# A change to a kernel

A Trainium2 kernel in raw Bass. Each change is traced through the code before it is run; then its result is given, and at the end why.

## The inputs

From the reference program:

~~~python
D_MODEL = 2048
BATCH = 1
SEQ = 256
DEPTH = 1
CHUNK = 64
HEAD_DIM = 64
N_HEADS_SWA = 16
N_KV_SWA = 4
N_HEADS_FOX = 16
WINDOW = 128
WINDOW_CHUNKS = WINDOW // CHUNK
Q_BLOCK = 128
ROPE_THETA = 10000.0
D_FF = 5632
CONV_W = 3
EPS = 1e-5
NEG_INF = -1e30
MIX_WIDTH = (N_HEADS_SWA + N_HEADS_FOX) * HEAD_DIM
SWA_Q = N_HEADS_SWA * HEAD_DIM
SWA_KV = N_KV_SWA * HEAD_DIM
FOX_W = N_HEADS_FOX * HEAD_DIM
IN_SPLITS = (SWA_Q, SWA_KV, SWA_KV, FOX_W, FOX_W, FOX_W, N_HEADS_FOX)
IN_WIDTH = SWA_Q + 2 * SWA_KV + 3 * FOX_W + N_HEADS_FOX
kernel_name = "hymba_swa_sink_fox_convffn"
_drawn_inputs = setup_inputs
def setup_inputs(seed: int = 0) -> dict:
    key = jax.random.key(seed)
    ks = jax.random.split(key, 14)
    f32 = jnp.float32
    x = jax.random.normal(ks[0], (BATCH, SEQ, D_MODEL), f32)
    norm_mix = 1.0 + 0.02 * jax.random.normal(ks[1], (DEPTH, D_MODEL), f32)
    w_in = jax.random.normal(ks[2], (DEPTH, D_MODEL, IN_WIDTH), f32) * D_MODEL ** -0.5
    sinks = 0.5 * jax.random.normal(ks[3], (DEPTH, N_HEADS_SWA), f32)
    b_f = jax.random.uniform(ks[4], (DEPTH, N_HEADS_FOX), f32, 1.0, 5.0)
    w_o = jax.random.normal(ks[5], (DEPTH, MIX_WIDTH, D_MODEL), f32) * MIX_WIDTH ** -0.5
    norm_ffn = 1.0 + 0.02 * jax.random.normal(ks[6], (DEPTH, D_MODEL), f32)
    w_up = jax.random.normal(ks[7], (DEPTH, D_MODEL, 2 * D_FF), f32) * D_MODEL ** -0.5
    conv_w = jax.random.normal(ks[8], (DEPTH, CONV_W, 2 * D_FF), f32) * CONV_W ** -0.5
    conv_b = 0.01 * jax.random.normal(ks[9], (DEPTH, 2 * D_FF), f32)
    w_down = jax.random.normal(ks[10], (DEPTH, D_FF, D_MODEL), f32) * D_FF ** -0.5
    norm_final = 1.0 + 0.02 * jax.random.normal(ks[11], (D_MODEL,), f32)
    return {"x": x, "norm_mix": norm_mix, "w_in": w_in, "sinks": sinks, "b_f": b_f,
            "w_o": w_o, "norm_ffn": norm_ffn, "w_up": w_up, "conv_w": conv_w,
            "conv_b": conv_b, "w_down": w_down, "norm_final": norm_final}
def setup_inputs(seed=0):
    import zlib
    import numpy as np
    out = dict(_drawn_inputs(seed))
    spreads = {}
    factors = {'norm_mix': 5.78, 'sinks': 8.0, 'norm_ffn': 3.85, 'conv_b': 8.0, 'norm_final': 2.909}
    for name, (base, spread) in spreads.items():
        noise = np.random.default_rng([zlib.crc32(name.encode()), seed]).standard_normal(out[name].shape)
        drawn = base * np.exp(spread * noise) if base else spread * noise
        out[name] = __import__('jax').numpy.asarray(drawn.astype(out[name].dtype))
    for name, factor in factors.items():
        out[name] = (out[name] * factor).astype(out[name].dtype)
    return out
~~~

## The kernel

This version passes the check below. Parts that the changes do not touch are left out, as marked.

~~~python
import numpy as np
import concourse.bass as bass
from concourse import mybir
from contextlib import ExitStack
F32 = mybir.dt.float32
R32 = mybir.dt.float32r
ALU = mybir.AluOpType
ACT = mybir.ActivationFunctionType
AX = mybir.AxisListType
P = 128
D = 2048
S = 256
KB = D // P
MT = S // P
HD = 64
NKV = 4
NH = 16
F = 5632
FB = F // P
EPS = 1e-5
QSCALE = HD ** -0.5
COL_QA, COL_KA, COL_VA = 0, 1024, 1280
# ... lines 23 to 29 stand in the diff
SLOT = 4 * VA_COLS
QUADS = 4
UP_STEPS = FB // 2
QUAD_STEPS = 8
UP_DVE_STEPS = 8
GROUPS = D // 512
DOWN_TILES = FB // 2
T_KA = 4
# ... lines 38 to 40 left out
PAIRS = KB // 2
# ... lines 42 to 46 left out
LAST = RING
# ... lines 48 to 50 left out
WO_LAST = [max(s for s, (g, _) in enumerate(WO_ORDER) if g == n) for n in range(GROUPS)]
WO_FIRST = [min(s for s, (g, _) in enumerate(WO_ORDER) if g == n) for n in range(GROUPS)]
# ... lines 53 to 56 left out
ACT_EXP = {15: 0, NEXT: 1}
DVE_NORM = {NEXT: 0, NEXT + 1: 1}
TURN_A = NEXT + 1
TURN = {NEXT + 2: 0, NEXT + 3: 1}
# ... lines 61 to 67 stand in the diff
    def loop(self, i, first, per):
        self.base, self.k = self.base + self.k - first * per, 0
        self.i, self.per = i, per
    def end(self, passes_end):
        assert self.k == self.per, f"steps per pass: {self.k}"
        self.base, self.k, self.i, self.per = self.base + passes_end * self.per, 0, 0, 0
    def done(self, ins):
        ins.then_inc(self.sem, 1)
        self.k += 1
    def wait(self):
        self.eng.wait_ge(self.sem, self.i * self.per + (self.base + self.k))
# ... lines 79 to 85 left out
def program(nc, x, norm_mix, w_in, sinks, b_f, w_o, norm_ffn, w_up, conv_w, conv_b, w_down, norm_final,
            ident_c, tri_c, mask_b_c, cos_c, sin_c, out):
    ctx = ExitStack()
    with ctx:
# ... lines 90 to 93 left out
        def sem(name):
            return ctx.enter_context(nc.semaphore(name))
        raw = sb("raw", [P, RING, SLOT])
        hi = sb("hi", [P, RING, SLOT], R32)
        lo = sb("lo", [P, RING, SLOT], R32)
        nat = sb("nat", [P, MT, D])
        act_at = sbuf.cursor
        act_split = sb("act_split", [P, 2, KB, S], R32)
        act_hi, act_lo = act_split[:, 0], act_split[:, 1]
        ident = sb("ident", [P, P])
# ... lines 104 to 130 left out
        nlf_hi = sb("nlf_hi", [P, MT, NH], R32)
        nlf_lo = sb("nlf_lo", [P, MT, NH], R32)
        nft = sb("nft", [NH, S])
        fcum = sb("fcum", [P, MT, NH])
# ... lines 135 to 139 left out
        bf_b = sb("bf_b", [P, NH])
# ... lines 141 to 145 left out
        tri = sb("tri", [P, S], R32)
        sbuf.cursor = key_bias_at
        key_bias = sb("key_bias", [P, NH, 384])
# ... lines 149 to 160 left out
        sbuf.cursor = act_at
        gfin = sb("gfin", [P, D])
        sq_out = sb("sq_out", [P, MT, 512])
        z_gain = sb("z_gain", [P, MT, 512])
# ... lines 165 to 171 stand in the diff
        up_banks = [[tr_ps[:, 0], tr_ps[:, 1]], [pj[:, 0], pj[:, 1]]]
        d_w = [sem(f"d_w{i}") for i in range(RING)]
        d_x = [sem(f"d_x{i}") for i in range(4)]
        d_bias = [sem(f"d_bias{i}") for i in range(4)]
# ... lines 176 to 181 stand in the diff
        half_s, kq_s, evac_d, evac_a = sem("half_s"), sem("kq_s"), sem("evac_d"), sem("evac_a")
        ones_s = sem("ones_s")
        rms1_root, rms1_done, diag_done, rms1_ps, r1b_done = (sem(n) for n in (
            "rms1_root", "rms1_done", "diag_done", "rms1_ps", "r1b_done"))
        f_abs, f_ln, nlf_s, fcum_ps, fcum_s, nft_ps, nft_s, nft_out, bias_s = (sem(n) for n in (
            "f_abs", "f_ln", "nlf_s", "fcum_ps", "fcum_s", "nft_ps", "nft_s", "nft_out",
            "bias_s"))
        tri_s, kta_s, swap_s, krope_s, nsink_s, quad_s, fq_s = (sem(n) for n in (
            "tri_s", "kta_s", "swap_s", "krope_s", "nsink_s", "quad_s", "fq_s"))
        va_s, never_s, sa_s, sf_s, maxa_s, expa_s, read_s, negmax_s, exp_s, proba_s, prob_s = (sem(n) for n in (
            "va_s", "never_s", "sa_s", "sf_s", "maxa_s", "expa_s", "read_s", "negmax_s", "exp_s", "proba_s", "prob_s"))
        pt_ps, pt_s, pv_s, mixhi_s, mixlo_s = (sem(n) for n in ("pt_ps", "pt_s", "pv_s", "mixhi_s", "mixlo_s"))
        y_s, yt_ps, yhi_s, ylo_s, ysq_s, y2_tot, y2_root, r2_s, diag2_s, r2_ps, r2b_s = (sem(n) for n in (
            "y_s", "yt_ps", "yhi_s", "ylo_s", "ysq_s", "y2_tot", "y2_root", "r2_s", "diag2_s", "r2_ps", "r2b_s"))
        pad_s, upr_s, u_s, c0_s, conv_s, silu_s, gated_s, ghi_s, glo_s = (sem(n) for n in (
            "pad_s", "upr_s", "u_s", "c0_s", "conv_s", "silu_s", "gated_s", "ghi_s", "glo_s"))
        z_s, zsq_s, z_tot, z_root, z_rms, fin_a, fin_d, part_s, last_s = (sem(n) for n in (
            "z_s", "zsq_s", "z_tot", "z_root", "z_rms", "fin_a", "fin_d", "part_s", "last_s"))
        nft_dram = nc.dram_tensor("nft_dram", (NH, S), F32).ap()
# ... lines 201 to 204 left out
        def narrow(t, slot):
            return t[:, slot, 0:TILE].rearrange("p (c n) -> p c n", c=4)
        def wide(t, slot):
            return t[:, slot, 0:TILE].rearrange("p (c n) -> p c n", c=2)
        def with_gates(t, slot):
            return t[:, slot].rearrange("p (c n) -> p c n", c=4)
        flat = prob[:]
        rows = flat[:, D:D + 5 * P].rearrange("p (j n) -> p j n", j=5)
# ... lines 213 to 217 left out
        sc_a = sc_ps[:].rearrange("p h (i n) -> p (h i) n", i=4)
# ... lines 219 to 230 left out
        g1 = cst[:, 0:KB]
        g2 = cst[:, KB:2 * KB]
        def tap(j, b, n=1):
            return cst[:, bass.ds(32 + 88 * j + b, n)]
        block = ctx.enter_context(nc.Block())
        @block.sync
        def _(sp):
            def load_x(c):
# ... lines 239 to 252 stand in the diff
                sp.wait_ge(lo_done, t - (RING - 1))
                sp.dma_start(dst, src).then_inc(d_w[slot], 16)
            def load_unit(t, w, col, kts=range(4)):
                for k, kt in enumerate(kts):
                    load(t + k, k, narrow(raw, k), w[kt][:, :, bass.ds(col, 256)])
            load_unit(T_KA, win, COL_KA, range(2))
            for dst, src in ((cos_t[:], cos_c), (sin_t[:], sin_c), (tri_f[:], tri_c), (mask_b[:], mask_b_c)):
                sp.dma_start(dst, src).then_inc(d_tab, 16)
            for k in range(2, 4):
                load(T_KA + k, k, narrow(raw, k), win[k][:, :, COL_KA:COL_KA + 256])
            with sp.Fori(0, QUADS) as j:
                for n, col in enumerate((COL_QA, COL_KF, COL_QF, COL_VF)):
                    load_unit(j * QUAD_TILES + (T_QUAD + 4 * n), win, j * 256 + col)
            for s, (n, pair) in enumerate(WO_ORDER):
                load(T_WO + s, s % RING, wide(raw, s % RING), wo[pair][:, :, n * 512:(n + 1) * 512])
            with sp.Fori(0, UP_STEPS) as i:
                load_unit(i * UP_TILES + T_UP, wup, i * 256)
                load_unit(i * UP_TILES + (T_UP + 4), wup, i * 256 + F)
            with sp.Fori(0, GROUPS // 2) as g:
                for k in range(2 * DOWN_TILES):
                    n, kt = divmod(k, DOWN_TILES)
                    load(g * (2 * DOWN_TILES) + (T_DOWN + k), k % RING, wide(raw, k % RING),
                         wdn[kt][:, :, bass.ds(g * 1024 + n * 512, 512)])
            for m in range(MT):
                for k in (1, 0, 2, 3):
                    if k == 0 and m == 1:
                        continue
                    if k == 0:
                        sp.wait_ge(fin_a, 1)
                    else:
                        sp.wait_ge(fin_d, 3 * m + k)
                    cols = slice(OUT_CUTS[k], OUT_CUTS[k + 1])
                    sp.dma_start(out[0, m * P:(m + 1) * P, cols], nat[:, m, cols]).then_inc(d_out, 16)
            sp.wait_ge(d_out, 128)
        @block.gpsimd
        def _(pool):
            pool.memset(ones[:], 1.0).then_inc(ones_s, 1)
            for j in range(3):
                pool.dma_start(rows[0:2 * FB, 1 + j], conv_w[0, j].rearrange("(b p) -> b p", p=P)).then_inc(d_cnv, 16)
            pool.dma_start(rows[0:2 * FB, 4], conv_b.rearrange("a (b p) -> (a b) p", p=P)).then_inc(d_cnv, 16)
            for dst, src in ((nsink[:, 0], sinks[0].partition_broadcast(P)), (nsink[:, 1], sinks[0].partition_broadcast(P)), (bf_b[:], b_f[0].partition_broadcast(P))):
                pool.dma_start(dst, src).then_inc(d_cst, 16)
            for c in range(4):
                pool.wait_ge(d_x[c], 32)
            pool.wait_ge(evac_a, 1)
            pool.wait_ge(va_s, 2)
            pool.wait_ge(nlf_s, 2)
            pool.wait_ge(fcum_s, 1)
# ... lines 301 to 306 left out
            pool.tensor_copy(fq[:], fcum[:, :, 0:4]).then_inc(fq_s, 1)
# ... lines 308 to 315 left out
            with pool.Fori(1, QUADS) as j:
                pool.wait_ge(mixlo_s, j * 2)
                copy_group_a(j)
                pool.tensor_copy(fq[:], fcum[:, :, bass.ds(j * 4, 4)]).then_inc(fq_s, 1)
            pool.wait_ge(mm_done, T_DOWN)
            pool.dma_start(gfin[:], norm_final.partition_broadcast(P)).then_inc(d_gf, 16)
# ... lines 322 to 344 stand in the diff
                    i = o ^ 32
                    ins = act.activation(swap[o:o + 32].rearrange("p a n -> p (a n)"), part[i:i + 32], ACT.Copy, scale=scale)
                ins.then_inc(swap_s, 1)
            def cross_half(pair, dst):
                act.activation(dst[:], pj[:, 2 * pair:2 * pair + 2, S:2 * S], ACT.Copy).then_inc(half_s, 1)
# ... lines 350 to 366 stand in the diff
                    act.wait_ge(rms1_done, 1)
                    act.wait_ge(mm_done, 4)
                    for m in range(MT):
                        ins = act.activation(va[:, 2 * m], pj[:, m, 0:256], ACT.Copy, scale=r1c[:, m:m + 1])
                    ins.then_inc(evac_a, 1)
                if s == 1:
# ... lines 373 to 391 stand in the diff
                    for i in range(8):
                        act.activation(prob_a[:, i], sc_a[:, i], ACT.Exp, bias=stat_a[:, 0, i:i + 1],
                                       accum_out=stat_a[:, 1, i:i + 1])
                    act.activation(stat_a[:, 3], stat_a[:, 2], ACT.Exp).then_inc(expa_s, 1)
                if s in ACT_EXP:
                    p = ACT_EXP[s]
                    act.wait_ge(negmax_s, q * 2 + (p + 1))
                    for t, (c0, c1) in enumerate(((0, 128), (128, 384))):
                        for h in range(2):
                            pr = prob_f[:, p, h, c0:c1]
                            ins = act.activation(pr, pr, ACT.Exp, bias=stat_f[:, p, 0, 2 * t + h:2 * t + h + 1],
                                                 accum_out=stat_f[:, p, 1, 2 * t + h:2 * t + h + 1])
                    ins.then_inc(exp_s, 1)
                if s == TURN_A:
                    act.wait_ge(pt_ps, q * 3 + 1)
                    act.activation(prob_t[:, 0:1024].rearrange("p (h n) -> p h n", h=2), tr_ps[:], ACT.Copy).then_inc(pt_s, 1)
                if s in TURN:
                    p = TURN[s]
                    act.wait_ge(pt_ps, q * 3 + (p + 2))
                    act.activation(turned_f[:, p], tr_ps[:, :, 0:384], ACT.Copy).then_inc(pt_s, 1)
                if s == EVACUATE:
                    for n, chunk in enumerate((0, 8)):
                        act.wait_ge(pv_s, q * 2 + (n + 1))
                        act.activation(mix_hi[:, bass.ds(q * 2 + chunk, 2), :].rearrange("p a n -> p (a n)"), tr_ps[:, n],
                                       ACT.Copy).then_inc(mixhi_s, 1)
            def quad(j, attend):
                for s in range(QUAD_TILES):
                    if s in (8, 12):
                        act.wait_ge(mm_done, j * QUAD_TILES + (T_QUAD + s))
# ... lines 421 to 426 left out
                    split_hi(j * QUAD_TILES + (T_QUAD + s + LEAD), (s + LEAD) % RING)
                    if s == 4:
                        act.wait_ge(mm_done, j * QUAD_TILES + (T_QUAD + 4))
# ... lines 430 to 439 left out
                    elif s == 2:
                        act.wait_ge(krope_s, 1)
                        for h in range(2):
                            for e in range(2):
# ... lines 444 to 449 stand in the diff
                        act.activation(cst[:, 2 * KB:384], tr_ps[:, 1, 128:480], ACT.Copy).then_inc(cst_c, 1)
                    elif s == 3:
                        act.activation(small[:, 24:25], eps, ACT.Exp)
                    attention(s, j)
                    if s == 15:
                        act.wait_ge(mm_done, j * QUAD_TILES + (T_QUAD + 16))
                        values(pj[:, 2], vf)
# ... lines 457 to 459 left out
            def y_squares(n):
                if n > 0:
                    act.wait_ge(ysq_s, MT * n)
                for m in range(MT):
                    act.wait_ge(y_s, 2 * n + m + 1)
                    act.activation(ysq[:, m], nat[:, m, n * 512:(n + 1) * 512], ACT.Square,
                                   accum_out=ss2[:, m, n:n + 1]).then_inc(ysq_s, 1)
            def y_hi(n):
                for b in range(4):
# ... lines 469 to 471 left out
                    act.activation(act_hi[:, k], yt_banks[b // 2][:, (b % 2) * S:(b % 2 + 1) * S], ACT.Copy,
                                   scale=g2[:, k:k + 1]).then_inc(yhi_s, 1)
            for s, (n, pair) in enumerate(WO_ORDER):
# ... lines 475 to 480 left out
            def up_step(i, first):
                for s in range(UP_TILES):
# ... lines 483 to 486 left out
                    if first and s == 1:
                        act.wait_ge(y2_tot, 1)
                        act.activation(root2, tot2, ACT.Sqrt, bias=eps, scale=1.0 / D).then_inc(y2_root, 1)
                    if first and s == 3:
                        act.wait_ge(r2_ps, 1)
                        act.activation(r2b[:], pj[:, 2, 0:S], ACT.Copy).then_inc(r2b_s, 1)
                    if s in (3, 7):
                        v = s // 4
                        act.wait_ge(mm_done, i * UP_TILES + (T_UP + s + 1))
                        for b in range(2):
                            act.activation(up_r[:, b], up_banks[v][b][:, S:2 * S], ACT.Copy).then_inc(upr_s, 1)
                        split_hi(i * UP_TILES + (T_UP + s + RING), s % RING)
                        for b in range(2):
                            act.wait_ge(u_s, i * 4 + (2 * v + b + 1))
                            act.activation(conv_o[:, v, b], ub[:, v, b, 2:S + 2], ACT.Identity,
                                           scale=tap(2, i * 2 + (b + v * FB)), bias=tap(3, i * 2 + (b + v * FB))).then_inc(c0_s, 1)
# ... lines 503 to 507 left out
                    if s == 7:
                        for b in range(2):
                            act.wait_ge(gated_s, i * 2 + (b + 1))
                            act.activation(g_hi[:, bass.ds(i * 2 + b, 1), :].rearrange("p a n -> p (a n)"), silu[:, b],
                                           ACT.Copy).then_inc(ghi_s, 1)
# ... lines 513 to 515 left out
            def squares(n):
                if n > 0:
                    act.wait_ge(zsq_s, n)
                for m in range(MT):
                    act.wait_ge(z_s, 2 * n + (m + 5))
                    ins = act.activation(sq_out[:, m], nat[:, m, n * 512:(n + 1) * 512], ACT.Square,
                                         accum_out=ss3[:, m, n:n + 1])
                ins.then_inc(zsq_s, 1)
            for t in range(GROUPS * DOWN_TILES):
                if t == 3:
                    act.activation(small[:, 24:25], eps, ACT.Sqrt)
                if 0 < t and T_DOWN + t + LEAD < T_END:
                    split_hi(T_DOWN + t + LEAD, (t + LEAD) % RING)
# ... lines 529 to 531 left out
            for m in range(MT):
                act.wait_ge(z_s, 2 * 3 + m + 5)
                act.activation(sq_out[:, m], nat[:, m, 3 * 512:D], ACT.Square, accum_out=ss3[:, m, 3:4]).then_inc(zsq_s, 1)
                act.wait_ge(zsq_s, 4 + m)
                act.activation(root3[:, m:m + 1], ss3[:, m, 3:4], ACT.Sqrt, bias=part3[:, m:m + 1],
                               scale=1.0 / D).then_inc(z_root, 1)
                act.wait_ge(z_rms, m + 4)
                act.activation(nat[:, m, 0:OUT_CUTS[1]], nat[:, m, 0:OUT_CUTS[1]], ACT.Copy,
                               scale=r3[:, m:m + 1]).then_inc(fin_a, 1)
            act.wait_ge(fin_a, 2)
            act.dma_start(out[0, P:2 * P, 0:OUT_CUTS[1]], nat[:, 1, 0:OUT_CUTS[1]]).then_inc(d_out, 16)
        @block.vector
        def _(dve):
# ... lines 545 to 574 stand in the diff
                dve.wait_ge(half_s, n)
                dve.tensor_tensor(dst[:], dst[:], pj[:, 2 * pair:2 * pair + 2, 0:S], ALU.add).then_inc(evac_d, 1)
                dve.wait_ge(evac_d, n)
            def rope(dst, scale):
                st.done(dve.scalar_tensor_tensor(rope_a[:], rope_a[:], scale,
# ... lines 580 to 583 left out
            for s in range(4):
                split_lo(T_KA + s + LEAD, (s + LEAD) % RING)
                if s == 1:
                    dve.wait_ge(evac_a, 1)
                    for m in range(MT):
                        st.done(dve.scalar_tensor_tensor(fg[:, 0, m], pj[:, m, 256:VA_COLS], r1c[:, m:m + 1],
                                                         bf_b[:], ALU.mult, ALU.add))
# ... lines 591 to 596 stand in the diff
                    st.wait()
# ... lines 598 to 604 stand in the diff
                    st.wait()
                if s == 3:
                    join_halves(1, rope_a, 1)
            def attention(s, q):
                if s == SOFTMAX:
# ... lines 610 to 616 left out
                    dve.tensor_tensor(stat_a[:, 2], stat_a[:, 0], nsv, ALU.subtract).then_inc(maxa_s, 1)
                for p in range(2) if s == SOFTMAX else ():
# ... lines 619 to 622 left out
                    for t, (c0, c1) in enumerate(((0, 128), (128, 384))):
# ... lines 624 to 641 left out
                if s in DVE_NORM:
# ... lines 643 to 646 left out
                    for t, (c0, c1) in enumerate(((0, 128), (128, 384))):
                        pr = prob_f[:, p, :, c0:c1]
# ... lines 649 to 651 left out
                if s == EVACUATE:
                    for n, chunk in enumerate((0, 8)):
                        dve.wait_ge(mixhi_s, q * 2 + (n + 1))
                        mh = mix_hi[:, bass.ds(q * 2 + chunk, 2), :].rearrange("p a n -> p (a n)").bitcast(F32)
                        dve.tensor_tensor(mix_lo[:, bass.ds(q * 2 + chunk, 2), :].rearrange("p a n -> p (a n)"), tr_ps[:, n], mh,
                                          ALU.subtract).then_inc(mixlo_s, 1)
            def quad(j, attend):
                for s in range(QUAD_TILES):
                    if s in (8, 12):
                        pair, dst, scale = (1, kf, 1.0) if s == 8 else (0, qf, QSCALE)
# ... lines 662 to 698 left out
            def y_lo(n):
                for b in range(4):
# ... lines 701 to 703 left out
                    dve.scalar_tensor_tensor(act_lo[:, k], yt_banks[b // 2][:, (b % 2) * S:(b % 2 + 1) * S],
                                             g2[:, k:k + 1], act_hi[:, k].bitcast(F32), ALU.mult,
                                             ALU.subtract).then_inc(ylo_s, 1)
            for s, (n, pair) in enumerate(WO_ORDER):
                split_lo(T_WO + s + LEAD, (s + LEAD) % RING)
                attention(s + NEXT, QUADS - 1)
                if s in WO_LAST:
                    dve.wait_ge(mm_done, T_WO + s + 1)
# ... lines 712 to 714 left out
            def up_step(i, first):
                if not first:
                    st.loop(i, 1, UP_DVE_STEPS)
                for s in range(UP_TILES):
# ... lines 719 to 724 left out
                    if first and s == 1:
# ... lines 726 to 730 left out
                        for m in range(MT):
                            dve.tensor_scalar(diag2[:, m], ident[:], r2c[:, m:m + 1], None, ALU.mult).then_inc(diag2_s, 1)
# ... lines 733 to 770 left out
            def make_z(n, tiles):
                bank = sc_ps if n % 2 == 0 else tr_ps
                for m in tiles:
                    dve.tensor_tensor(nat[:, m, n * 512:(n + 1) * 512], bank[:, m],
                                      nat[:, m, n * 512:(n + 1) * 512], ALU.add).then_inc(z_s, 1)
# ... lines 776 to 781 left out
            for t in range(GROUPS * DOWN_TILES):
# ... lines 783 to 785 left out
                if kt == DOWN_TILES - 1 and n < 3:
                    dve.wait_ge(mm_done, T_DOWN + t + 1)
# ... lines 788 to 796 left out
            for m in range(MT):
# ... lines 798 to 800 left out
                st.done(dve.tensor_tensor(z_gain[:, m], nat[:, m, 3 * 512:D], gfin[:, 3 * 512:D], ALU.mult))
# ... lines 802 to 805 left out
                for c0, c1 in zip(OUT_CUTS[1:3], OUT_CUTS[2:4]):
                    dve.tensor_scalar(nat[:, m, c0:c1], nat[:, m, c0:c1], r3[:, m:m + 1], None, ALU.mult).then_inc(fin_d, 1)
                dve.wait_ge(zsq_s, 4 + m)
                dve.tensor_scalar(nat[:, m, 3 * 512:D], z_gain[:, m], r3[:, m:m + 1], None, ALU.mult).then_inc(fin_d, 1)
        @block.tensor
        def _(pe):
            pe.wait_ge(ones_s, 1)
            def warm(count):
                for n in range(count):
                    pe.matmul(tr_ps[:, 0, 0:P], ones[:], ones[:], start=True, stop=True)
            warm(WARM)
# ... lines 817 to 837 stand in the diff
                return pe.matmul(dst, a_lo, b_hi, start=False, stop=True, skip_group_check=True)
            def features(t, slot, pair, kt, first):
                pe.wait_ge(lo_done, t + 1)
                wh, wl = narrow(hi, slot), narrow(lo, slot)
                for c in range(4):
                    k = 4 * kt + c
                    for b in range(2):
                        bank = pj[:, 2 * pair + b]
                        pe.matmul(bank.rearrange("p (a n) -> p a n", a=2), wh[:, c, b * P:(b + 1) * P], act_split[:, :, k, :],
                                  start=first and c == 0, stop=False, skip_group_check=True)
                        ins = pe.matmul(bank[:, 0:S], wl[:, c, b * P:(b + 1) * P], act_hi[:, k], start=False, stop=True,
                                        skip_group_check=True)
                ins.then_inc(mm_done, 1)
            def tokens(t, slot, bank, kt, first, scores_ready):
                pe.wait_ge(lo_done, t + 1)
                wh, wl = narrow(hi, slot), narrow(lo, slot)
                for c in range(4):
                    for m in range(MT):
                        k = 4 * kt + c
                        if c == 3 and m == 1 and kt == PE_SCORES % 4:
                            scores_ready()
                        ins = mm3(bank[:, m * S:(m + 1) * S], act_hi[:, k, m * P:(m + 1) * P],
                                  act_lo[:, k, m * P:(m + 1) * P], wh[:, c], wl[:, c],
# ... lines 861 to 878 stand in the diff
                    pe.wait_ge(ones_s, 1)
                    pe.wait_ge(diag_done, 2)
# ... lines 881 to 896 stand in the diff
                pe.wait_ge(evac_d, j * 3 + 4)
                pe.wait_ge(kq_s, j * 2 + 2)
                if attend:
# ... lines 900 to 902 left out
                else:
                    pe.wait_ge(never_s, 1)
                    pe.wait_ge(cst_c, 2)
            def scores_a():
                for g, chunks, keys in ((0, (0, 3), (0, 128)), (1, (1, 2), (0, 64))):
                    for p in range(2):
                        for c in range(2):
                            for h in range(2):
                                half, c0 = slice(h * HD, (h + 1) * HD), g * 256 + p * P
                                n = 64 if chunks[c] == 0 else P
                                ins = pe.matmul(sc_ps[c * 64:c * 64 + 64, h, c0:c0 + n],
                                                qa[half, p, chunks[c] * 64:chunks[c] * 64 + 64],
                                                kq[half, keys[c]:keys[c] + n], start=g == 0 and p == 0, stop=True,
                                                skip_group_check=True)
# ... lines 917 to 935 left out
            def values_fox(q):
                pe.wait_ge(evac_a, q + 2)
                for p in range(2):
                    for k in range(2):
                        for h in range(2):
                            i = p * 2 + h
                            ins = pe.matmul(tr_ps[h * HD:(h + 1) * HD, 1, p * S + k * P:(p + 1) * S], vf[:, k, i * HD:(i + 1) * HD],
                                            turned_f[:, p, h, k * S:S + k * P], start=p == 0 and k == 0, stop=k == 1,
                                            skip_group_check=True)
                ins.then_inc(pv_s, 1)
            def attention(s, q):
                if s == TURN_A:
                    pe.wait_ge(proba_s, q + 1)
                    for i in range(8):
                        ins = pe.transpose(tr_ps[:, i // 4, i % 4 * P:(i % 4 + 1) * P], prob_a[:, i], ident[:])
                    ins.then_inc(pt_ps, 1)
                if s in TURN:
# ... lines 953 to 955 left out
                    for h in range(2):
                        for c in range(3):
                            ins = pe.transpose(tr_ps[:, h, c * P:(c + 1) * P], prob_f[:, p, h, c * P:(c + 1) * P], ident[:])
# ... lines 959 to 962 left out
            def quad(j, attend):
                for s in range(QUAD_TILES):
                    n, kt = divmod(s, 4)
                    if kt == 0:
                        if n == 0:
                            if attend:
                                pe.wait_ge(evac_d, j * 3 + 1)
                                pe.wait_ge(read_s, j * 2)
                            else:
                                pe.wait_ge(evac_a, 1)
                        if n == 1:
                            if attend:
                                pe.wait_ge(evac_a, j + 1)
                            else:
                                pe.wait_ge(evac_d, 1)
                        if n == 2:
# ... lines 979 to 983 left out
                        features(t, kt, n % 2, kt, kt == 0)
                    else:
                        tokens(t, kt, pj[:, 2], kt, kt == 0, lambda: scores_ready(j, attend))
# ... lines 987 to 998 stand in the diff
                    if s == PE_SCORES:
                        scores_a()
                        scores_fox(0)
# ... lines 1002 to 1005 left out
            def turn_y(n):
                if n > 0:
                    pe.wait_ge(ylo_s, 4 * n)
                for b in range(4):
                    for m in range(MT):
# ... lines 1011 to 1013 left out
                        ins = pe.transpose(yt_banks[b // 2][:, o:o + P], nat[:, m, k * P:(k + 1) * P], ident[:])
                    if b % 2 == 1:
                        ins.then_inc(yt_ps, 1)
            for s, (n, pair) in enumerate(WO_ORDER):
# ... lines 1018 to 1028 left out
                pe.wait_ge(lo_done, T_WO + s + 1)
# ... lines 1030 to 1035 left out
                ins.then_inc(mm_done, 1)
# ... lines 1037 to 1041 left out
            def up_step(i, first):
                for s in range(UP_TILES):
# ... lines 1044 to 1052 left out
                    pe.wait_ge(lo_done, i * UP_TILES + (T_UP + s + 1))
# ... lines 1054 to 1061 left out
                    ins.then_inc(mm_done, 1)
# ... lines 1063 to 1072 left out
            def down(n, kt, tiles):
                bank = sc_ps if n % 2 == 0 else tr_ps
                slot = (n * DOWN_TILES + kt) % RING
# ... lines 1076 to 1082 left out
            for n in range(GROUPS):
                for kt in range(DOWN_TILES - (LAST if n == 3 else 0)):
# ... lines 1085 to 1088 left out
                    pe.wait_ge(lo_done, T_DOWN + n * DOWN_TILES + kt + 1)
                    down(n, kt, range(MT)).then_inc(mm_done, 1)
            for m in range(MT):
                for kt in range(DOWN_TILES - LAST, DOWN_TILES):
                    if m == 0:
                        pe.wait_ge(lo_done, T_DOWN + 3 * DOWN_TILES + kt + 1)
                    ins = down(3, kt, [m])
                ins.then_inc(last_s, 1)
def constants():
# ... lines 1098 to 1101 left out
    tri = np.triu(np.ones((P, P), np.float32))
    q, k = np.arange(P)[:, None], np.arange(S)[None, :]
    def mask(valid):
        both = np.concatenate([valid(q, k[:, :P]), valid(q + P, k)], axis=1)
# ... lines 1106 to 1125 left out
~~~

## The check

Each version is built for the chip and then run in the instruction-level simulator with its race detector on. The run must end, and the outputs must be finite and agree with the reference within bounds. A version can fail by a data race, a semaphore race, a deadlock, NaN or inf, wrong values, a read of memory that it has not written, or a refusal by the build. The simulator fills memory that was never written with NaN and refuses most reads of bytes that still belong to an earlier tile. The race detector takes semaphore waits and drains, with what follows from them, as order. Queue order serves between TensorE's matmuls and transposes, except in the row-tile case below; on another engine it does not order a compute instruction's write after an earlier compute instruction's read, whatever the distance. It also counts as data races, when nothing orders them, two engines on one PSUM bank and 32-partition quadrant, reads included; two matmuls from different row tiles of one tiling mode into one bank and quadrant; and two Pool instructions in which different Q7 cores both read or both write the same 16 partitions, the cores being counted from each operand's start partition. A wait on an engine's compute instruction covers its earlier compute instructions. Most reads of SBUF or PSUM bytes last written under another tensor's name are refused, padding included.

## Change 1, to the kernel above

~~~diff
--- before.py
+++ after.py
@@ -23,7 +23,7 @@
 COL_QF, COL_KF, COL_VF, COL_F = 1536, 2560, 3584, 4608
 RING = 4
 WARM = 8
-WARM_AGAIN = (6, 3)
+WARM_AGAIN = 6
 LEAD = 3
 TILE = 1024
 VA_COLS = 256 + NH
@@ -61,7 +61,7 @@
 PE_VALUES = NEXT + 4
 EVACUATE = NEXT + 5
 BIAS_SLOTS = [6, 9, 10, 11]
-X_THEN = [3, 7, 11]
+X_TURN_AFTER = 1
 class Steps:
     def __init__(self, eng, sem):
         self.eng, self.sem, self.base, self.k, self.i, self.per = eng, sem, 0, 0, 0, 0
@@ -165,7 +165,8 @@
         pj = ps("pj", [P, 4, 512])
         sc_ps = ps("sc_ps", [P, 2, 512])
         tr_ps = ps("tr_ps", [P, 2, 512])
-        x_banks = [pj[:, 0], pj[:, 1], pj[:, 2], sc_ps[:, 0], sc_ps[:, 1], tr_ps[:, 0], tr_ps[:, 1], pj[:, 3]]
+        x_six = [pj[:, 2], sc_ps[:, 0], sc_ps[:, 1], tr_ps[:, 1], tr_ps[:, 0], pj[:, 3]]
+        x_banks = [x_six[c % 6] for c in range(KB)]
         wo_banks = [(sc_ps[:, 0], sc_ps[:, 1]), (pj[:, 1], pj[:, 2])]
         yt_banks = (pj[:, 3], pj[:, 0])
         fox_banks = [(tr_ps[:, 0], tr_ps[:, 1]), (pj[:, 3], pj[:, 0])]
@@ -176,6 +177,7 @@
         d_id, d_nrm, d_cnv, d_cst, d_tab, d_gf, d_out = (sem(n) for n in (
             "d_id", "d_nrm", "d_cnv", "d_cst", "d_tab", "d_gf", "d_out"))
         hi_done, lo_done, mm_done = sem("hi_done"), sem("lo_done"), sem("mm_done")
+        hi_part, lo_part = sem("hi_part"), sem("lo_part")
         act_step, dve_step, pool_step = sem("act_step"), sem("dve_step"), sem("pool_step")
         cst_t, cst_c = sem("cst_t"), sem("cst_c")
         x_t, xhi, xlo = sem("x_t"), sem("xhi"), sem("xlo")
@@ -239,14 +241,8 @@
                 for m in range(MT):
                     sp.dma_start(nat[:, m, c * 512:(c + 1) * 512],
                                  x[0, m * P:(m + 1) * P, c * 512:(c + 1) * 512]).then_inc(d_x[c], 16)
-            load_x(0)
-            sp.dma_start(rows[0:KB, 0], norm_mix.rearrange("a (b p) -> (a b) p", p=P)).then_inc(d_nrm, 16)
             for c in range(4):
-                if c == 1:
-                    load_x(1)
-                    load_x(2)
-                if c == 2:
-                    load_x(3)
+                load_x(c)
                 sp.dma_start(with_gates(raw, c)[:, :, 0:256], win[c][:, :, COL_VA:COL_VA + 256]).then_inc(d_w[c], 16)
                 sp.dma_start(with_gates(raw, c)[:, :, 256:VA_COLS], win[c][:, :, COL_F:COL_F + NH]).then_inc(d_w[c], 16)
             def load(t, slot, dst, src):
@@ -322,23 +318,27 @@
         @block.scalar
         def _(act):
             act.dma_start(ident[:], ident_c).then_inc(d_id, 16)
+            act.dma_start(rows[0:KB, 0], norm_mix.rearrange("a (b p) -> (a b) p", p=P)).then_inc(d_nrm, 16)
             act.dma_start(rows[KB:2 * KB, 0], norm_ffn.rearrange("a (b p) -> (a b) p", p=P)).then_inc(d_nrm, 16)
             st = Steps(act, act_step)
             def split_hi(t, slot):
                 act.wait_ge(d_w[slot], (t - slot) * (16 // RING) + 32)
-                if not (isinstance(t, int) and t < RING):
-                    act.wait_ge(mm_done, t - (RING - 1))
-                n = SLOT if isinstance(t, int) and t < T_KA else TILE
-                act.activation(hi[:, slot, 0:n], raw[:, slot, 0:n], ACT.Copy).then_inc(hi_done, 1)
+                act.wait_ge(mm_done, t - (RING - 1))
+                act.activation(hi[:, slot, 0:TILE], raw[:, slot, 0:TILE], ACT.Copy).then_inc(hi_done, 1)
+            def split_hi_part(t, c):
+                act.wait_ge(d_w[t], 32)
+                ins = act.activation(with_gates(hi, t)[:, c], with_gates(raw, t)[:, c], ACT.Copy)
+                ins.then_inc(hi_done if c == 3 else hi_part, 1)
             act.wait_ge(cst_t, 1)
             act.activation(cst[:, 0:2 * KB], pj[:, 3, 0:2 * KB], ACT.Copy).then_inc(cst_c, 1)
             act.wait_ge(cst_c, 1)
             for c in range(KB):
                 act.wait_ge(x_t, c // 2 + 1)
-                act.activation(act_hi[:, c], x_banks[c // 2][:, (c % 2) * S:(c % 2 + 1) * S], ACT.Copy,
+                act.activation(act_hi[:, c], x_banks[c][:, 0:S], ACT.Copy,
                                scale=g1[:, c:c + 1]).then_inc(xhi, 1)
-                if c in X_THEN:
-                    split_hi(X_THEN.index(c), X_THEN.index(c))
+                if c % 2 == 1:
+                    split_hi_part(c // 4, c % 4 - 1)
+                    split_hi_part(c // 4, c % 4)
             def rope_swap(scale):
                 part = rope_a[:].rearrange("p a n -> p (a n)")
                 for o in range(0, P, 32):
@@ -350,17 +350,17 @@
             def values(bank, dst):
                 act.activation(dst[:, 0], bank[:, 0:S], ACT.Copy, scale=r1c[:, 0:1])
                 act.activation(dst[:, 1], bank[:, S:2 * S], ACT.Copy, scale=r1c[:, 1:2]).then_inc(evac_a, 1)
-            split_hi(3, 3)
-            act.wait_ge(d_x[3], 32)
+            for c in range(4):
+                act.wait_ge(d_x[c], 32)
             for m in range(MT):
+                split_hi(4 + m, m)
                 if m > 0:
                     st.wait()
                 st.done(act.activation(flat[:, 0:D], nat[:, m, :], ACT.Square, accum_out=ss1[:, m:m + 1]))
-                split_hi(4 + m, m)
+            split_hi(6, 2)
             act.wait_ge(pad_s, 1)
             st.wait()
             act.activation(root1, ss1, ACT.Sqrt, bias=eps, scale=1.0 / D).then_inc(rms1_root, 1)
-            split_hi(6, 2)
             for s in range(4):
                 split_hi(T_KA + s + LEAD, (s + LEAD) % RING)
                 if s == 0:
@@ -373,19 +373,16 @@
                     act.wait_ge(evac_a, 1)
                     act.activation(va[0:64, 1], va[64:128, 0], ACT.Copy).then_inc(va_s, 1)
                     act.activation(va[64:128, 1], va[0:64, 2], ACT.Copy).then_inc(va_s, 1)
+                if s == 2:
                     act.wait_ge(f_abs, 1)
                     st.done(act.activation(fg[:, 2], fg[:, 1], ACT.Exp, scale=-1.0))
                     st.wait()
                     act.activation(fg[:, 3], fg[:, 2], ACT.Ln, bias=1.0).then_inc(f_ln, 1)
-                if s == 2:
                     act.wait_ge(rms1_ps, 1)
                     act.activation(r1b[:], sc_ps[:, 0, 0:S], ACT.Copy).then_inc(r1b_done, 1)
                 if s == 3:
                     act.wait_ge(mm_done, T_KA + 4)
                     cross_half(1, rope_a)
-                    act.wait_ge(fcum_ps, 1)
-                    act.activation(fcum[:].rearrange("p a n -> p (a n)"), tr_ps[:, 0, 0:MT * NH], ACT.Copy,
-                                   scale=-1.0).then_inc(fcum_s, 1)
             def attention(s, q):
                 if s == SOFTMAX:
                     act.wait_ge(maxa_s, q + 1)
@@ -444,6 +441,9 @@
                                 act.activation(kta[h * 64:h * 64 + 64, e::2, :], qa[e * 64:e * 64 + 64],
                                                ACT.Copy).then_inc(kta_s, 1)
                     elif s == 1:
+                        act.wait_ge(fcum_ps, 1)
+                        act.activation(fcum[:].rearrange("p a n -> p (a n)"), tr_ps[:, 0, 0:MT * NH], ACT.Copy,
+                                       scale=-1.0).then_inc(fcum_s, 1)
                         act.wait_ge(nft_ps, 1)
                         act.activation(nft[:], sc_ps[0:NH, 1, 0:S], ACT.Copy).then_inc(nft_s, 1)
                         act.wait_ge(cst_t, 2)
@@ -545,30 +545,37 @@
             st = Steps(dve, dve_step)
             def split_lo(t, slot):
                 dve.wait_ge(hi_done, t + 1)
-                n = SLOT if isinstance(t, int) and t < T_KA else TILE
-                dve.tensor_tensor(lo[:, slot, 0:n], raw[:, slot, 0:n], hi[:, slot, 0:n].bitcast(F32),
+                dve.tensor_tensor(lo[:, slot, 0:TILE], raw[:, slot, 0:TILE], hi[:, slot, 0:TILE].bitcast(F32),
                                   ALU.subtract).then_inc(lo_done, 1)
+            def split_lo_part(t, c):
+                if c == 3:
+                    dve.wait_ge(hi_done, t + 1)
+                else:
+                    dve.wait_ge(hi_part, 3 * t + c + 1)
+                ins = dve.tensor_tensor(with_gates(lo, t)[:, c], with_gates(raw, t)[:, c], with_gates(hi, t)[:, c].bitcast(F32),
+                                        ALU.subtract)
+                ins.then_inc(lo_done if c == 3 else lo_part, 1)
             dve.memset(small[:, 92:93], 0.0).then_inc(z_s, 4)
             dve.memset(eps, EPS).then_inc(pad_s, 1)
             dve.wait_ge(cst_c, 1)
             for c in range(KB):
-                dve.wait_ge(xhi, c // 2 * 2 + 2)
-                dve.scalar_tensor_tensor(act_lo[:, c], x_banks[c // 2][:, (c % 2) * S:(c % 2 + 1) * S], g1[:, c:c + 1],
+                dve.wait_ge(xhi, c + 1)
+                dve.scalar_tensor_tensor(act_lo[:, c], x_banks[c][:, 0:S], g1[:, c:c + 1],
                                          act_hi[:, c].bitcast(F32), ALU.mult, ALU.subtract).then_inc(xlo, 1)
-                if c in X_THEN:
-                    split_lo(X_THEN.index(c), X_THEN.index(c))
-            split_lo(3, 3)
+                if c % 2 == 1:
+                    split_lo_part(c // 4, c % 4 - 1)
+                    split_lo_part(c // 4, c % 4)
             dve.wait_ge(d_cst, 48)
             dve.tensor_scalar(nsink[:], nsink[:], -1.0, None, ALU.mult).then_inc(nsink_s, 1)
             split_lo(4, 0)
             split_lo(5, 1)
+            split_lo(6, 2)
             dve.wait_ge(rms1_root, 1)
             dve.reciprocal(r1c, root1).then_inc(rms1_done, 1)
             dve.wait_ge(rms1_done, 1)
             dve.wait_ge(d_id, 16)
             for m in range(MT):
                 dve.tensor_scalar(diag[:, m], ident[:], r1c[:, m:m + 1], None, ALU.mult).then_inc(diag_done, 1)
-            split_lo(6, 2)
             dve.wait_ge(d_tab, 64)
             dve.tensor_copy(tri[:], tri_f[:]).then_inc(tri_s, 1)
             def join_halves(pair, dst, n):
@@ -591,6 +598,7 @@
                     st.wait()
                     dve.scalar_tensor_tensor(fg[:, 1], fg[:, 0], -1.0, fg[:, 0], ALU.mult, ALU.max).then_inc(f_abs, 1)
                     st.done(dve.tensor_scalar(fg[:, 4], fg[:, 0], 0.0, None, ALU.min))
+                if s == 2:
                     dve.wait_ge(f_ln, 1)
                     st.wait()
                     st.done(dve.tensor_tensor(fg[:, 5], fg[:, 3], fg[:, 4], ALU.subtract))
@@ -598,7 +606,6 @@
                     dve.tensor_copy(nlf_hi[:], fg[:, 5]).then_inc(nlf_s, 1)
                     dve.wait_ge(nlf_s, 1)
                     dve.tensor_tensor(nlf_lo[:], fg[:, 5], nlf_hi[:].bitcast(F32), ALU.subtract).then_inc(nlf_s, 1)
-                if s == 2:
                     dve.wait_ge(r1b_done, 1)
                     st.done(dve.tensor_tensor(cos_r[:], cos_t[:], r1b[:], ALU.mult))
                     st.done(dve.tensor_tensor(sin_r[:], sin_t[:], r1b[:], ALU.mult))
@@ -817,21 +824,20 @@
             pe.wait_ge(d_id, 16)
             def turn_x_pair(pr):
                 pe.wait_ge(d_x[pr // 2], 32)
-                if pr == 7:
-                    pe.wait_ge(cst_c, 1)
-                for b in range(2):
+                for c in (2 * pr, 2 * pr + 1):
+                    if c == 5:
+                        pe.wait_ge(cst_c, 1)
+                    if c >= 6:
+                        pe.wait_ge(xlo, c - 5)
                     for m in range(MT):
-                        o = b * S + m * P
-                        c = 2 * pr + b
-                        ins = pe.transpose(x_banks[pr][:, o:o + P], nat[:, m, c * P:(c + 1) * P], ident[:])
+                        ins = pe.transpose(x_banks[c][:, m * P:(m + 1) * P], nat[:, m, c * P:(c + 1) * P], ident[:])
                 ins.then_inc(x_t, 1)
-            for pr in range(4):
+            for pr in range(2):
                 turn_x_pair(pr)
                 if pr == 0:
                     pe.wait_ge(d_nrm, 32)
                     pe.transpose(pj[:, 3, 0:2 * KB], rows[0:2 * KB, 0, :], ident[0:2 * KB, 0:2 * KB]).then_inc(cst_t, 1)
-                if pr in (1, 3):
-                    warm(WARM_AGAIN[pr // 2])
+            warm(WARM_AGAIN)
             def mm3(dst, a_hi, a_lo, b_hi, b_lo, start=False):
                 pe.matmul(dst, a_hi, b_hi, start=start, stop=False, skip_group_check=True)
                 pe.matmul(dst, a_hi, b_lo, start=False, stop=False, skip_group_check=True)
@@ -861,18 +867,21 @@
                                   start=first and c == 0 and m == 0)
                 ins.then_inc(mm_done, 1)
             for kt in range(4):
-                pe.wait_ge(lo_done, kt + 1)
                 wh, wl = with_gates(hi, kt), with_gates(lo, kt)
                 for c in range(4):
                     k = 4 * kt + c
-                    pe.wait_ge(xlo, k + 1 if k else 4)
+                    pe.wait_ge(xlo, k + 1)
+                    if c == 3:
+                        pe.wait_ge(lo_done, kt + 1)
+                    else:
+                        pe.wait_ge(lo_part, 3 * kt + c + 1)
                     for m in range(MT):
                         ins = mm3(pj[:, m, 0:VA_COLS], act_hi[:, k, m * P:(m + 1) * P],
                                   act_lo[:, k, m * P:(m + 1) * P], wh[:, c], wl[:, c], start=k == 0)
+                    if c == X_TURN_AFTER and kt < 3:
+                        for pr in (2 * kt + 2, 2 * kt + 3):
+                            turn_x_pair(pr)
                 ins.then_inc(mm_done, 1)
-                if kt == 0:
-                    for pr in range(4, 8):
-                        turn_x_pair(pr)
             for kt in range(4):
                 features(T_KA + kt, kt, 1, kt, kt == 0)
                 if kt == 2:
@@ -881,16 +890,6 @@
                     for m in range(MT):
                         ins = pe.matmul(sc_ps[:, 0, m * P:(m + 1) * P], ones[:], diag[:, m], start=True, stop=True)
                     ins.then_inc(rms1_ps, 1)
-                if kt == 3:
-                    pe.wait_ge(nlf_s, 2)
-                    pe.wait_ge(tri_s, 1)
-                    for m in range(MT):
-                        for k in range(m + 1):
-                            t0 = 0 if k == m else P
-                            for n, part in enumerate((nlf_hi, nlf_lo)):
-                                ins = pe.matmul(tr_ps[:, 0, m * NH:(m + 1) * NH], tri[:, t0:t0 + P], part[:, k],
-                                                start=m == 0 and k == 0 and n == 0, stop=True, skip_group_check=True)
-                    ins.then_inc(fcum_ps, 1)
             def scores_ready(j, attend):
                 pe.wait_ge(quad_s, j + 1)
                 pe.wait_ge(krope_s, j + 2)
@@ -987,12 +986,20 @@
                     if attend:
                         attention(s + NEXT, j - 1)
                     elif s == 1:
+                        pe.wait_ge(nlf_s, 2)
+                        pe.wait_ge(tri_s, 1)
+                        for m in range(MT):
+                            for k in range(m + 1):
+                                t0 = 0 if k == m else P
+                                for n, part in enumerate((nlf_hi, nlf_lo)):
+                                    ins = pe.matmul(tr_ps[:, 0, m * NH:(m + 1) * NH], tri[:, t0:t0 + P], part[:, k],
+                                                    start=m == 0 and k == 0 and n == 0, stop=True, skip_group_check=True)
+                        ins.then_inc(fcum_ps, 1)
                         for n, c0, c1 in ((0, 0, S), (1, P, S)):
                             ins = pe.matmul(sc_ps[0:NH, 1, c0:c1], fg[:, 5, n], tri_f[:, 0:c1 - c0], start=n == 0,
                                             stop=n == 1, skip_group_check=True)
                         ins.then_inc(nft_ps, 1)
                         pe.wait_ge(d_cnv, 64)
-                        pe.wait_ge(fcum_s, 1)
                         for k in range(4):
                             ins = pe.transpose(tr_ps[:, 1, 128 + 88 * k:216 + 88 * k], rows[0:88, 1 + k, :], ident[0:88, 0:88])
                         ins.then_inc(cst_t, 1)
~~~

### Trace

1. Hunks in order.
   - `WARM_AGAIN` becomes a scalar. `X_THEN` gives way to `X_TURN_AFTER = 1`.
   - `x_banks` now has 16 entries over six banks: pj2, sc0, sc1, tr1, tr0, pj3.
   - New semaphores `hi_part` and `lo_part`.
   - SP loads x and the gated weights in plain order. The norm_mix row DMA moves to the ACT queue.
   - `split_hi` loses its early case; `split_hi_part` splits one quarter of a 4×272 slot. `split_lo_part` mirrors it.
   - ACT and DVE per-chunk loops use `x_banks[c][:, 0:S]`. ACT squares and splits are reordered.
   - ACT: exp/ln move to s == 2; the `fcum` evacuation moves into quad s == 1.
   - DVE: `split_lo(6, 2)` is earlier; the nlf work moves from s == 1 to s == 2.
   - PE: transposes are interleaved with the value matmuls, with waits on `xlo` and `lo_part`.
   - PE: the fcum matmuls, with `wait_ge(nlf_s, 2)` and `wait_ge(tri_s, 1)`, leave the K tile kt == 3 and go to quad 0, s == 1. The PE wait on `fcum_s` is gone.

2. Is a transpose bank reused too early? Chunk 6 goes to pj2, last holding chunk 0, after `pe.wait_ge(xlo, c - 5)`, that is xlo >= 1. DVE chunk 0 incremented xlo after waiting xhi >= 1, so both readers are finished. Chunk 11 (pj3) waits xlo >= 6, meaning chunk 5 was read; chunk 15 (tr1) waits xlo >= 10, meaning chunk 9 was read. Chunk 5 goes to pj3, which held the norm gains, and `pe.wait_ge(cst_c, 1)` covers the ACT read. Chunk 4 goes to tr0, written only by PE warm matmuls before. ACT and DVE share a chunk's bank only through `wait_ge(xhi, c + 1)`. These orders hold.

3. Can the start-up cycle on itself? PE transposes chunks 0 to 3, then at k = 0 wants xlo >= 1 and lo_part >= 1. ACT does chunks 0 and 1 on x_t >= 1, then parts (0,0) and (0,1) on d_w[0] >= 32, which two DMAs supply. DVE follows. At k = 1 PE has xlo 2 and lo_part 2, and then turns pairs 2 and 3, giving x_t 4. ACT chunks 2 and 3 needed only x_t 2. At kt = 1, c = 0, xlo >= 5 needs chunk 4, already turned, and lo_part >= 4 comes after chunk 5 on DVE, also turned. At kt = 2 pairs 6 and 7 need at most xlo 10, exactly what k = 9 has already waited for. At kt = 3, c = 3, lo_done >= 4 comes after chunk 15. No cycle appears.

4. Do the part counts match? c = 1 gives (0,0),(0,1); c = 3 gives (0,2),(0,3); c = 15 gives (3,2),(3,3). `hi_part` for (t, c) is number 3t + c + 1, as DVE waits. Four `hi_done` and four `lo_done` arise from the c == 3 parts. SP's load of t = 4 waits lo_done >= 1; that increment follows all four part reads of raw slot 0 on DVE, and a wait covers earlier instructions. ACT's reads precede through `hi_part` and `hi_done`.

5. ACT's reordered squares: `split_hi(4, 0)` waits d_w[0] >= 48 and mm_done >= 1, both reachable. `split_hi(5, 1)` needs mm_done 2 and `split_hi(6, 2)` needs 3, and PE's value loop needs nothing later from ACT. DVE's `split_lo(6, 2)` before rms1_root only needs hi_done 7, which ACT issues before the root. The norm rows still sum to d_nrm 32.

6. Is the value accumulator disturbed? It lives in pj0 and pj1, columns 0:272, start at k == 0. The interleaved transposes touch only the other six banks, and by the PSUM page of the Trainium skill a starting write clears bits only in its own bank, so the open groups survive. The K features then write pj2 and pj3, after k = 15 has waited xlo >= 16. Sound.

7. Now the removed block. The old K tile kt == 3 held `pe.wait_ge(nlf_s, 2)`. What else did that wait order? DVE at s == 1 does `dve.wait_ge(evac_a, 1)` and reads `pj[:, m, 256:VA_COLS]` into fg for m = 0, 1. nlf_s came after those reads, so PE knew they were complete before quad 0. Now the wait stands inside `elif s == 1`, after the features call of step 0, and step 0 already writes.

8. Step 0 of quad 0 on PE: n = 0, kt = 0, attend false, so `pe.wait_ge(evac_a, 1)`, then `features(t, kt, n % 2, kt, kt == 0)` with pair 0. Its banks are pj0 and pj1, and it writes all 512 columns with start. Columns 256:272 are those DVE reads. evac_a 1 is raised by ACT after its own copies; DVE's reads wait on that same value, so it orders neither PE nor DVE against the other.

9. Does lo_done close it? DVE increments: t = 0..3 give 4; t = 4, 5, 6 give 7; K-loop s == 0 splits t = 7, giving 8; s == 1 first runs `split_lo(T_KA + s + LEAD, ...)`, t = 8, giving 9, and only then the fg reads. The K loops cover tiles 4 to 7, so quad 0 begins at tile 8, and its step 0 waits lo_done >= 9. The ninth increment precedes the fg reads in issue, so it does not cover them. The tenth, at s == 2, would, but only PE step 1 waits for it.

10. Any other PE wait between? K tiles wait lo_done 5 to 8; kt == 2 adds ones_s and diag_done 2, and diag is made before the K loop. ACT's evac_a 1 depends on rms1_done and mm_done 4. None is downstream of fg. The lines around n == 2 are left out; the shown n == 0 branch has only evac_a, and nothing printed supplies the order. So DVE's reads and PE's writes of pj0 and pj1 are unordered, on the same bytes and in the same banks and quadrants.

11. Remaining moved pieces. ACT's fcum copy reads tr0 while PE transposes constants into tr1: different banks, so dropping the `fcum_s` wait there is harmless. ACT waits for f_abs at s == 2; DVE raises it at s == 1 without needing ACT's s == 2. f_ln then frees DVE, and r1b depends only on rms1_ps, issued at K tile 2. PE's quad step 1 waits nlf_s 2, which needs none of its later work. No deadlock.

12. Weighing: the bank rotation, counts and start-up chain hold. The one fault is the lost order of DVE's gate-column reads against PE's first quad features into pj0 and pj1. In time the reads may well come first, leaving values right, but the detector goes by waits. The forecast is a data race, with a hidden wait in the left-out lines as the only remaining doubt.

Verdict before the run: it fails with a data race (chance of passing: 8 in 100).

### Result

The version failed with a data race.

~~~text
PsumBankConflict: PSUM bank conflict (core 0): PE WRITE(pj) and the earlier DVE READ(pj) both use PSUM bank 0, partitions 0-31, and nothing orders them: the earlier instruction is DVE instruction #45 and engine PE is only synchronized with DVE instructions through #44.
Prior Instruction I-1994 : DVE TensorScalarPtr wait:S[evac_a]>=1 out=[dt.float32@fg_78_set:[[256, 128], [1, 16]]] in=[dt.float32@pj_set+256:[[2048, 128], [1, 16]], dt.float32@small_58_set+6:[[96, 128], [1, 1]], dt.float32@bf_b_88_set:[[16, 128], [1, 16]]] op0=AluOpType.mult reverse0=False op1=AluOpType.add reverse1=False apply_transpose=False is_tensor_scalar_addr=False is_scalar_tensor_tensor=True is_tensor_tensor_scan=False negate_second_output=False  update:S[dve_step]++1
Current Instruction I-3194 :  PE Matmult wait:S[lo_done]>=9 out=[dt.float32@pj_set:[[2048, 128], [1, 512]]] in=[dt.float32r@act_split_53_set:[[8192, 128], [4096, 2], [1, 256]], dt.float32r@hi_50_set:[[4352, 128], [1, 128]]] start_tensor_calc=True stop_tensor_calc=False tile_size=(128, 128) tile_position=(0, 0) 
~~~

## Trying a fix

Steps 7 to 9 found this: DVE #45 is the m = 0 read of `pj[:, m, 256:VA_COLS]`, and the Matmult waiting `lo_done` >= 9 is quad 0's first features write. `f_abs` follows both reads, so PE must wait for it there.

~~~diff
--- before.py
+++ after.py
@@ -970,4 +970,5 @@
                             else:
                                 pe.wait_ge(evac_a, 1)
+                                pe.wait_ge(f_abs, 1)
                         if n == 1:
                             if attend:
~~~

`f_abs` is raised once, by DVE after `st.wait()` on both gate reads, so `f_abs` >= 1 orders banks 0 and 1. Those reads need `evac_a` 1 and `hi_done` 9, which rest on K tiles that PE has already issued: no cycle. The `fcum` and `nft` evacuations stay ahead of the scores through `cst_c` 2. What remains is a second fault in left-out lines or aliased memory. Chance of passing: 88 in 100.

The patched version passed the check.

The run confirms that the one wait closes the race and that no second fault shows; the patched version was not run on a chip. It cures the fault and keeps the whole change. PE's first quad step now also waits for the `f_abs` operation itself. The forecast's "rest on K tiles" is false for `evac_a` 1: it needs `mm_done` 4, the value tiles, and `rms1_done`. "Must wait for it there" is too strong: a wait after K tile 3 would also serve.

## Why change 1 failed

The rule comes from the check's text: accesses by two engines to one PSUM bank and quadrant need an order between them, from a wait or a drain and what follows from it. Before the change, `pe.wait_ge(nlf_s, 2)` in K tile kt == 3 ordered DVE's reads of `pj[:, m, 256:VA_COLS]` before quad 0's first features write.

A chip is exposed too (not run). The Trainium skill's PSUM page says a TensorE write and a VectorE read together on one bank and quadrant raise PSUM_COLLISION and mostly corrupt the read. A write that lands first would also replace the gate sums.

The trace in hindsight. The forecast was right. Steps 7 to 9 decided it and hold. Step 10 left a doubt over the omitted lines around n == 2; the message settles that nothing orders the pair. Step 12's remark that the reads may well come first is a guess about timing. Steps 2 to 6, on bank rotation, part counts and the start-up chain, agree with the printed code, and the patched version keeps all of it.

To carry over. When a block holding a wait moves later, past accesses of its own engine, list every access of the other engines that the wait covered, not only the data the block uses. Then count whether the semaphore values still waited for are raised before or after those accesses in the other engine's issue order.
